# A change to a kernel

A Trainium2 kernel in raw Bass. Each change is traced through the code before it is run; then its result is given, and at the end why.

## The inputs

From the reference program:

~~~python
D_MODEL = 1024
BATCH = 1
SEQ = 512
DEPTH = 2
MEM_LEN = 256
EPS = 1e-6
NEG_INF = -1e30
FORCE_SCORE = 1e4
POOL_WIDTH = D_MODEL // 2
POOL_WINDOWS = (2, 4, 8, 16)
POOL_GROUPS = len(POOL_WINDOWS)
POOL_GROUP_DIM = POOL_WIDTH // POOL_GROUPS
DN_WIDTH = D_MODEL - POOL_WIDTH
DN_HEAD_DIM = 128
DN_HEADS = DN_WIDTH // DN_HEAD_DIM
DN_CONV = 4
DN_CHUNK = 64
A_SIZES = (POOL_WIDTH, DN_WIDTH, DN_WIDTH, DN_WIDTH, DN_WIDTH, DN_HEADS, DN_HEADS)
IN_A_COLS = POOL_WIDTH + 4 * DN_WIDTH + 2 * DN_HEADS
NSA_HEAD_DIM = 64
NSA_HEADS = D_MODEL // NSA_HEAD_DIM
NSA_GROUPS = 4
NSA_REP = NSA_HEADS // NSA_GROUPS
NSA_KV = NSA_GROUPS * NSA_HEAD_DIM
CMP_LEN = 32
CMP_STRIDE = 16
CMP_HIDDEN = 2 * NSA_HEAD_DIM
SLC_LEN = 64
SLC_TOP = 16
WINDOW = 512
NSA_QBLOCK = 32
C_SIZES = (D_MODEL, NSA_KV, NSA_KV, NSA_KV, NSA_KV, NSA_KV, NSA_KV, 3 * NSA_HEADS)
IN_C_COLS = D_MODEL + 6 * NSA_KV + 3 * NSA_HEADS
XA_HEADS = 4
XA_HEAD_DIM = D_MODEL // XA_HEADS
FF_DIM = 4 * D_MODEL
def setup_inputs(seed=0):
    out = dict(first_inputs(seed))
    for name, value in second_inputs(seed + 1).items():
        if name != "x":
            out[name + "_2"] = value
    return out
def setup_inputs(seed=0):
    import zlib
    import numpy as np
    out = dict(_drawn_inputs(seed))
    spreads = {}
    factors = {'c_pe_k': 8.0,
     'xa_ln': 8.0,
     'xa_mem_ln': 4.777,
     'a_q_gain_2': 8.0,
     'a_k_gain_2': 8.0,
     'a_sinks_2': 8.0,
     'b_conv_b_2': 8.0,
     'c_gamma_2': 8.0}
    for name, (base, spread) in spreads.items():
        noise = np.random.default_rng([zlib.crc32(name.encode()), seed]).standard_normal(out[name].shape)
        drawn = base * np.exp(spread * noise) if base else spread * noise
        out[name] = jnp.asarray(drawn.astype(out[name].dtype))
    for name, factor in factors.items():
        out[name] = (out[name] * factor).astype(out[name].dtype)
    return out
~~~

## The kernel

This version passes the check below. Parts that the changes do not touch are left out, as marked.

~~~python
from contextlib import ExitStack
import concourse.bass as bass
from concourse import mybir
F32 = mybir.dt.float32
U32 = mybir.dt.uint32
ALU = mybir.AluOpType
ACT = mybir.ActivationFunctionType
AX = mybir.AxisListType
P = 128
D = 1024
KB = D // P
T1 = 512
# ... lines 13 to 18 left out
NT2 = (T2 + P - 1) // P
# ... lines 20 to 29 left out
LIN = {}
# ... lines 31 to 33 left out
    LIN[_n] = dict(tiles=_tiles, ks=_ks, T=_T, tile0=_tile, unit0=_unit, units=_units)
# ... lines 35 to 37 left out
def evacuated(name):
    return 2 + LIN[name]["unit0"] + LIN[name]["units"]
# ... lines 40 to 47 left out
CONST_AT = {}
# ... lines 49 to 58 left out
PARAM_AT = {}
# ... lines 60 to 64 left out
NARROW = {"beta": (0, 4), "alpha": (4, 4), "nsa_gate": (8, 48), "ig": (56, 8), "fg": (64, 8)}
# ... lines 66 to 68 left out
NORM = {}
def _norm(name, per, groups):
    global _b, _g
    before = list(NORM.values())[-1]["group0"] if NORM else 0
    NORM[name] = dict(per=per, groups=groups, block0=_b, group0=_g, index=len(NORM), before=before)
# ... lines 74 to 78 left out
for _l in range(2):
    if _l:
        _norm("c", 8, 1)
    _norm(f"mem{_l}", 8, 1)
    _norm(f"xa{_l}", 8, 1)
    _norm(f"ff{_l}", 8, 1)
_norm("final", 8, 1)
_norm("A0", 8, 1)
_norm("A0_qk", 1, 10)
_norm("B", 8, 1)
_norm("B_h", 2, 8)
_norm("C", 8, 1)
# ... lines 91 to 96 stand in the diff
    return NORM[name]["index"] + 1
def spread_before(name):
    return sum(N["groups"] for N in NORM.values() if N["groups"] > 1 and N["index"] < NORM[name]["index"])
def pieces(t0):
    h = T2 // 2
    return [(c, max(t0, c * h), (c + 1) * h) for c in range(2) if max(t0, c * h) < (c + 1) * h]
def pair(view, T):
    return view if T <= 512 else view.rearrange("p (c t) -> p c t", c=2)
def build(nc, x_in, mem_in, meta_in, w_tiles, w_narrow, w_cmp, consts, pick_halves, params, out, stop=None):
    ctx = ExitStack()
    with ctx:
        def sb(name, shape, dt=F32):
            return ctx.enter_context(nc.sbuf_tensor(name, shape, dt))
        def sem(name):
            return ctx.enter_context(nc.semaphore(name))
        resid = sb("resid", [P, KB, T2])
        xn = sb("xn", [P, KB * T2])
        ring = [sb(f"ring{j}", [P, KB, NTW]) for j in range(2)]
        Z = sb("Z", [P, 32 * T2])
        AUX = sb("AUX", [P, 20 * T2])
        SCR = sb("SCR", [P, 12 * T2])
# ... lines 118 to 121 left out
        PL = ctx.enter_context(nc.psum_tensor("PL", [P, 4, 512], F32))
        PX = ctx.enter_context(nc.psum_tensor("PX", [P, 4, 512], F32))
        def K(name, a=0, b=None):
            at, w = CONST_AT[name]
            return cst[:, at + a:at + (w if b is None else b)]
        def K2(name, width):
            at = CONST_AT[name][0]
            return cst[:, at:at + width]
        def Q(name, a=0, b=None):
            at, w = PARAM_AT[name]
            return par[:, at + a:at + (w if b is None else b)]
        def blocks(buf, T, at=0, n=None):
            n = (buf.shape[1] // T - at) if n is None else n
            return buf[:, at * T:(at + n) * T].rearrange("p (b t) -> p b t", t=T)
        Z1, Z2 = blocks(Z, T1, 0, 32), blocks(Z, T2, 0, 32)
        X1, X2 = blocks(xn, T1, 0, 8), blocks(xn, T2, 0, 8)
        A1, A2 = blocks(AUX, T1, 0, 20), blocks(AUX, T2, 0, 20)
        S1, S2 = blocks(SCR, T1, 0, 12), blocks(SCR, T2, 0, 12)
# ... lines 140 to 145 stand in the diff
        ring_in = [sem("ring_in0"), sem("ring_in1")]
        lin_done = sem("lin_done")
        psum_free = sem("psum_free")
        ff_hid = sem("ff_hid")
        gate_done = sem("gate_done")
        norm_sq = sem("norm_sq")
# ... lines 152 to 157 stand in the diff
        act_step = sem("act_step")
        t_ps = sem("t_ps")
        t_sb = sem("t_sb")
        mile = sem("mile")
        amile = sem("amile")
        pick_in = sem("pick_in")
        pads = sem("pads")
# ... lines 165 to 172 left out
        o_done = sem("o_done")
# ... lines 174 to 184 left out
        hg_kt, hg_ktsb, hg_o, hg_osb, hg_ds, hg_st = (
            sem(n) for n in ("hg_kt", "hg_ktsb", "hg_o", "hg_osb", "hg_ds", "hg_st"))
# ... lines 187 to 190 left out
        N_S, N_BANK = 4, 3
# ... lines 192 to 256 left out
        vpad_a = Z[:, 20 * T2:20 * T2 + 3840].rearrange("p (k g c) -> p k g c", k=5, g=4)
# ... lines 258 to 279 left out
        JOBS, job0, group0 = {}, {}, {}
# ... lines 281 to 318 left out
        pick64 = AUX[0:20, 0:1280]
# ... lines 320 to 327 left out
        ML_USES = ["row", "row", "piece"]
# ... lines 329 to 332 left out
        def ml_bank(n, kind="row"):
            at = [i for i, k in enumerate(ML_USES) if k == kind][n - 1]
            return PX[:, at % 2, :]
        def last_of_half(j, c):
            return j == max(J for J, C, _a, _e in ML_PIECES if C == c)
        AC = AUX[:, 0:8 * T2].rearrange("p (h t) -> p h t", h=8)
# ... lines 339 to 347 left out
        def psb(Pt, b, T):
            return Pt[:, b, 0:T] if T <= 512 else Pt[:, b:b + 2, 0:T // 2]
        def halves(T):
            return [(0, 0, T)] if T <= 512 else [(0, 0, T // 2), (1, T // 2, T)]
        def norm_spec(name):
            L = lambda n, i, w=8: [Q(n, w * i + b, w * i + b + 1) for b in range(w)]
            r1b, r2b = [res1[:, b, :] for b in range(8)], [resid[:, b, :] for b in range(8)]
            x1b, x2b = [X1[:, b, :] for b in range(8)], [X2[:, b, :] for b in range(8)]
            if name == "a":
                return r1b, x1b, L("a_ln", 0), 1.0 / D, T1
# ... lines 358 to 364 stand in the diff
            if name == "final":
                return r1b, r1b, L("final_ln", 0), 1.0 / D, T1
            if name in ("A0", "B", "C", "A1"):
                return r2b, x2b, L("norm_gain", ("A0", "B", "C", "A1").index(name)), 1.0 / D, T2
            if name == "dn_qk":
                bl = [A1[:, b, :] for b in range(8)]
                return bl, bl, [float(P) ** -0.5] * 4 + [1.0] * 4, 1.0, T1
            if name == "dn_o":
                bl = [A1[:, 4 + b, :] for b in range(4)]
                return bl, bl, [Q("o_norm")] * 4, 1.0 / P, T1
            if name in ("A0_qk", "A1_qk"):
                i = int(name[1])
                bl = [Z2[:, b, :] for b in range(10)]
                return bl, bl, [Q("q_gain", i, i + 1)] * 8 + [Q("k_gain", i, i + 1)] * 2, 1.0 / 64, T2
            if name == "B_h":
                bl = [Z2[:, 16 + b, :] for b in range(16)]
                return bl, bl, L("b_h_gain", 0, 16), 1.0 / 256, T2
            if name == "C_o":
                bl = [Z2[:, b, :] for b in range(8)]
                return bl, bl, L("c_o_gain", 0), 1.0 / P, T2
        def evac(name):
            if name in ("a_in", "c_in"):
                return "copy", Z1[:, 0:20, :]
            if name in ("a_out", "c_out", "xo0", "xo1", "f20", "f21"):
                return "add", res1
            if name[:2] == "xk":
                return "copy", xk
            if name[:2] == "xv":
                return "copy", xv
            if name[:2] == "xq":
                return "copy", Z1[:, 0:8, :]
            if name[:2] == "f1":
                return "relu2", Z1
            if name in ("A0_in", "A1_in"):
                return "copy", Z2[:, 0:12, :]
            if name in ("B_in", "C_in"):
                return "copy", Z2
            if name in ("A0_z", "A1_z"):
                return "gate", Z2[:, 12:20, :]
            if name in ("B_og", "B_z"):
                return "gate", Z2[:, 16:32, :]
            if name == "C_z":
                return "gate", Z2[:, 0:8, :]
            return "add", resid
        def lin_src(name):
            T = LIN[name]["T"]
            if name[:2] in ("xk", "xv"):
# ... lines 412 to 417 stand in the diff
                return Z2[:, 12:20, :]
            if name == "B_out":
                return Z2[:, 16:32, :]
            if name == "C_out":
                return Z2[:, 0:8, :]
            return X2
        LAYERS = ["delta", "mem0", "ff0", "nsa", "mem1", "ff1", "final", "win0", "mlstm", "hgrn", "win1"]
        if stop is not None:
            LAYERS = LAYERS[:LAYERS.index(stop) + 1]
        LAST_LIN = {"delta": "a_out", "mem0": "xo0", "ff0": "f20", "nsa": "c_out", "mem1": "xo1", "ff1": "f21",
                    "final": "f21", "win0": "A0_out", "mlstm": "B_out", "hgrn": "C_out", "win1": "A1_out"}
        last_tile = LIN[LAST_LIN[LAYERS[-1]]]["tile0"] + LIN[LAST_LIN[LAYERS[-1]]]["tiles"]
        def layer_done(k):
# ... lines 431 to 436 stand in the diff
            def load(n, j):
                sp.dma_start(ring[j][:], w_tiles[bass.ds(n, 1)].rearrange("a p (k n) -> (a p) k n", k=KB)
                             ).then_inc(ring_in[j], 16)
            load(0, 0)
            load(1, 1)
            with sp.Fori(1, last_tile // 2) as i:
                for j in range(2):
                    sp.wait_ge(lin_done, 4 * i + 2 * j - 2)
                    load(2 * i + j, j)
            s, v = layer_done(len(LAYERS) - 1)
# ... lines 447 to 450 left out
        def _(pe):
            nt = [0]
            def t_step():
# ... lines 454 to 457 left out
                return PX[:, n % 4, :]
            def norm(name, ready=()):
                src, dst, gain, inv, T = norm_spec(name)
                N = NORM[name]
                G = N["groups"]
                at = 2 * (N["index"] % 2)
# ... lines 464 to 469 stand in the diff
                if name in ("A0_qk", "A1_qk"):
                    rows, lhs, pick = 2 * G, lambda b: K("sum_row64", 18 - 2 * b, 38 - 2 * b), pick64
                elif G > 1:
                    rows, lhs, pick = G, lambda b: K("sum_row", 7 - b // N["per"], 7 - b // N["per"] + G), K("pick")
                for b in range(n_blocks):
                    bb = N["block0"] + b
                    pe.wait_ge(norm_sq, bb + 1)
                    for c, a, e in halves(T):
                        mm = pe.matmul(PX[0:rows, at + c, 0:e - a], lhs(b), sq_buf[:, bb % 4, a:e],
                                       start=b == 0, stop=b == n_blocks - 1)
                    mm.then_inc(norm_sq_used, 1)
                if G == 1:
                    return
                pe.wait_ge(norm_rows, rooted(name))
                if name in ("A0_qk", "A1_qk"):
                    pe.wait_ge(pick_in, 16 * (int(name[1]) + 1))
                for g in range(G):
                    if g >= 2:
                        pe.wait_ge(norm_done, N["group0"] + g - 1)
                    for c, a, e in halves(T):
                        mm = pe.matmul(PX[:, 2 * (g % 2) + c, 0:e - a], pick[0:rows, P * g:P * g + P],
                                       std_buf[0:rows, N["index"] % 2, a:e], start=True, stop=True)
                    mm.then_inc(norm_bc, 1)
            def linear(name, ready):
                L = LIN[name]
                T, ks = L["T"], L["ks"]
                src = lin_src(name)
                for s, v in ready:
                    pe.wait_ge(s, v)
                step = max(2, ks)
                with pe.Fori(0, L["tiles"] // step) as i:
                    for t in range(step):
                        kc = t % ks
                        pe.wait_ge(ring_in[t % 2], (L["tile0"] // 2 + t // 2 + 1) * 16 + i * (8 * step))
                        for h in range(2):
                            if kc == 0:
                                pe.wait_ge(psum_free, L["unit0"] + 2 * (t // ks) + h + 1 + i * (2 * step // ks))
                            for k in range(KB):
                                for c, a, e in halves(T):
                                    mm = pe.matmul(PL[:, 2 * h + c, 0:e - a], ring[t % 2][:, k, P * h:P * h + P],
                                                   src[:, KB * kc + k, a:e],
                                                   start=kc == 0 and k == 0, stop=kc == ks - 1 and k == KB - 1)
                            mm.then_inc(lin_done, 1)
            def attention(name):
# ... lines 514 to 533 left out
                def values(n):
# ... lines 535 to 537 left out
                    if job["first"] and G >= 2:
                        pe.wait_ge(o_done, G - 1)
# ... lines 540 to 555 left out
            def delta():
                norm("a")
                linear("a_in", [(norm_done, normed("a"))])
                for name in ("beta", "alpha"):
                    at, w = NARROW[name]
# ... lines 561 to 569 left out
                pe.wait_ge(norm_done, normed("dn_qk"))
# ... lines 571 to 652 left out
            def memory(l, before):
                norm(f"mem{l}")
                linear(f"xk{l}", [(norm_done, normed(f"mem{l}"))])
                linear(f"xv{l}", [])
                norm(f"xa{l}")
                linear(f"xq{l}", [(norm_done, normed(f"xa{l}"))])
                pe.wait_ge(norm_std, rooted(f"xa{l}"))
                pe.wait_ge(psum_free, evacuated(f"xq{l}"))
# ... lines 661 to 666 left out
                attention(f"mem{l}")
                linear(f"xo{l}", [(o_done, group0[f"mem{l}"] + 16)])
            def feed_forward(l):
                norm(f"ff{l}")
                linear(f"f1{l}", [(norm_done, normed(f"ff{l}"))])
                linear(f"f2{l}", [(ff_hid, 32 * (l + 1))])
            def nsa():
                norm("c")
# ... lines 675 to 680 stand in the diff
                pe.wait_ge(psum_free, evacuated("c_in"))
                for blk in (8, 9, 10, 11):
                    ps = t_step()
                    pe.matmul(ps, K("half_swap"), Z1[:, blk, :], start=True, stop=True).then_inc(t_ps, 1)
                pe.wait_ge(t_sb, nt[0])
                pe.wait_ge(cmp_in, 16)
                for x in range(2):
# ... lines 688 to 702 left out
                for blk in (12, 16):
                    for b in range(2):
                        ps = t_step()
                        pe.matmul(ps, K("half_swap"), Z1[:, blk + b, :], start=True, stop=True).then_inc(t_ps, 1)
# ... lines 707 to 718 left out
            def window(i):
                n = f"A{i}"
                norm(n)
                linear(n + "_in", [(norm_done, normed(n))])
                pe.wait_ge(psum_free, evacuated(n + "_in"))
                norm(n + "_qk")
                pe.wait_ge(norm_done, normed(n + "_qk"))
                for b in range(10):
# ... lines 727 to 729 left out
                    for c, a, e in halves(T2):
                        mm = pe.matmul(PX[:, 2 * (r % 2) + c, 0:e - a], K("rope_swap"), Z2[:, b, a:e], start=True, stop=True)
                    mm.then_inc(rope_ps, 1)
                pe.wait_ge(rope_sb, 10 * i + 10)
                for j in range(NT2):
                    w = min(P, T2 - P * j)
                    ps = t_step()
                    for b in range(2):
                        mm = pe.transpose(ps[0:w, P * b:P * b + P], Z2[:, 10 + b, P * j:P * j + w], ident)
                    mm.then_inc(t_ps, 1)
                for b in range(2):
                    for c, a, e in halves(T2):
# ... lines 742 to 753 stand in the diff
                        ps = t_step()
                        for k in range(KB):
                            mm = pe.matmul(ps[0:w, 0:e - a], nar[:, k, at:at + w], X2[:, k, a:e], start=k == 0, stop=k == KB - 1)
                        mm.then_inc(t_ps, 1)
                pe.wait_ge(psum_free, evacuated("B_in"))
                for j in range(NT2):
# ... lines 760 to 767 left out
                for j in range(NT2):
# ... lines 769 to 829 left out
            def hgrn():
                norm("C")
                linear("C_in", [(norm_done, normed("C"))])
                pe.wait_ge(norm_std, rooted("C"))
                pe.wait_ge(psum_free, evacuated("C_in"))
# ... lines 835 to 868 left out
                def output(h, c):
# ... lines 870 to 873 left out
                    m = NT2 * h + c
                    if m >= 2:
                        pe.wait_ge(hg_osb, m - 1)
                    o = PL[:, 1 + 2 * (m % 2), 0:w]
                    pe.wait_ge(hg_st, (NT2 - 1) * h + c) if m else None
# ... lines 879 to 882 left out
                    if c < NT2 - 1:
                        pe.matmul(PL[:, 2, 0:P], kTt[h % 2][:, c, :], vt_c[:, c, P * h:P * h + P],
                                  start=True, stop=True).then_inc(hg_ds, 1)
                for h in range(8):
                    for v in range(NL):
                        level(h, v)
                        if v == 3:
                            keys_turned(h)
                        if h and 2 <= v < 2 + NT2:
                            output(h - 1, v - 2)
                for c in range(NT2):
# ... lines 894 to 900 stand in the diff
                if layer == "delta":
                    delta()
                elif layer in ("mem0", "mem1"):
                    memory(int(layer[3]), k)
                elif layer in ("ff0", "ff1"):
                    feed_forward(int(layer[2]))
                elif layer == "nsa":
                    nsa()
                elif layer == "final":
                    norm("final")
                elif layer in ("win0", "win1"):
                    window(int(layer[3]))
                elif layer == "mlstm":
                    mlstm()
                else:
                    hgrn()
        @block.scalar
        def _(act):
# ... lines 919 to 921 left out
                ins.then_inc(act_step, 1)
                act.wait_ge(act_step, own[0])
            nt = [0]
            am = [0]
            def t_step():
                n = nt[0]
# ... lines 928 to 943 stand in the diff
                act.activation(pair(std_buf[0:rows, N["index"] % 2, 0:T], T), psb(PX[0:rows], 2 * (N["index"] % 2), T),
                               ACT.Sqrt, scale=inv, bias=K("eps", 0, 1)[0:rows]).then_inc(norm_std, 1)
            def gate(name, func):
                L = LIN[name]
                T = L["T"]
                with act.Fori(0, L["tiles"] // 2) as i:
                    for r in range(4):
                        act.wait_ge(lin_done, 2 * L["tile0"] + r + 1 + i * 4)
                        act.wait_ge(gate_done, GATE0[name] + r - 1 + i * 4)
                        act.activation(pair(gate_tmp[:, r % 2, 0:T], T), psb(PL, 2 * (r % 2), T), func).then_inc(psum_free, 1)
            def attention(name):
                jobs, J0 = JOBS[name], job0[name]
                def exps(n):
# ... lines 957 to 959 left out
                    if job["sink"] is not None:
                        act.activation(es[b][0:nq], Q("sinks", job["sink"], job["sink"] + 1)[0:nq], ACT.Exp,
                                       bias=nm[b][0:nq])
                    if job["tab"] is not None:
                        src, scale = Sbuf[b], -1.0
                    else:
                        src, scale = sc_bank[J % N_BANK], job["scale"]
# ... lines 967 to 991 left out
            def delta(ready):
                norm("a", ready)
                for b in range(12):
                    act.wait_ge(conv_done, b + 1)
                    act.activation(A1[:, b, :], A1[:, b, :], ACT.Silu).then_inc(conv_act, 1)
# ... lines 997 to 1017 left out
                for dst in (ktm, vtm):
                    for c in range(4):
                        ps = t_step()
                        act.activation(dst[:, c], ps.rearrange("p (h d) -> p h d", h=4), ACT.Copy).then_inc(t_sb, 1)
# ... lines 1022 to 1026 left out
                for n in range(len(LEVELS) * 4):
# ... lines 1028 to 1030 left out
                    act.activation(Yb[n % 2], PX[:, n % 2, :].rearrange("p (h d) -> p h d", h=4), ACT.Copy).then_inc(dn_y, 1)
                for c in range(4):
# ... lines 1033 to 1035 left out
                    act.activation(VN, PX[:, 1, :].rearrange("p (h d) -> p h d", h=4), ACT.Copy).then_inc(st_vn, 1)
# ... lines 1037 to 1041 left out
            def memory(l, ready):
                norm(f"mem{l}", ready + [(mem_sem, 16 * (l + 1))])
# ... lines 1044 to 1049 left out
            def nsa(ready):
# ... lines 1051 to 1053 left out
                act.wait_ge(psum_free, evacuated("c_in"))
# ... lines 1055 to 1065 left out
                act.wait_ge(pads, 1)
# ... lines 1067 to 1085 left out
            def window(i, ready):
# ... lines 1087 to 1089 left out
                act.wait_ge(pads, 2 + i)
# ... lines 1091 to 1101 left out
            def mlstm(ready):
                norm("B", ready)
                for b in range(16):
                    act.wait_ge(conv_done, 12 + b + 1)
                    act.activation(Z2[:, b, :], sq_buf[:, b % 4, :], ACT.Silu, bias=Q("b_conv_b", b, b + 1)).then_inc(conv_act, 1)
# ... lines 1107 to 1157 left out
            def hgrn(ready):
# ... lines 1159 to 1162 left out
                for h in range(8):
                    act.wait_ge(psum_free, u0 + 3 + h)
                    act.activation(Z2[:, h, :], Z2[:, h, :], ACT.Silu).then_inc(hg_act, 1)
                for h in range(9):
                    if h < 8:
                        act.wait_ge(psum_free, u0 + 3 + 8 + h)
# ... lines 1169 to 1188 left out
                def output(h, c):
# ... lines 1190 to 1192 left out
                    act.activation(Z2[:, h, P * c:P * c + w], PL[:, 1 + 2 * (m % 2), 0:w], ACT.Copy).then_inc(hg_osb, 1)
# ... lines 1194 to 1218 left out
            act.sem_inc(psum_free, 2)
            act.wait_ge(io_in, 16 * IO_LOADS)
            for k, layer in enumerate(LAYERS):
                ready = [layer_done(k - 1)] if k else []
# ... lines 1223 to 1228 left out
                elif layer == "nsa":
                    nsa(ready)
                elif layer == "final":
                    norm("final", ready)
                elif layer in ("win0", "win1"):
                    window(int(layer[3]), ready)
                elif layer == "mlstm":
                    mlstm(ready)
                else:
                    hgrn(ready)
        @block.vector
        def _(dve):
# ... lines 1241 to 1243 left out
                ins.then_inc(dve_step, 1)
            def step(ins):
                counted(ins)
                dve.wait_ge(dve_step, own[0])
            nmile = [0]
            ntab = [0]
# ... lines 1250 to 1264 stand in the diff
                        rs = psb(PX, 2 * (g % 2), T)
                    for b in range(N["per"]):
                        i = g * N["per"] + b
# ... lines 1268 to 1279 stand in the diff
                per = max(2, ks)
                nu = 2 * per // ks
                if kind != "gate":
                    with dve.Fori(first, L["tiles"] // per) as i:
                        for r in range(nu):
                            dve.wait_ge(lin_done, 2 * (L["tile0"] + (r // 2) * ks + ks - 1) + r % 2 + 1 + i * (2 * per))
# ... lines 1286 to 1297 stand in the diff
                    with dve.Fori(0, L["tiles"] // per) as i:
                        for r in range(nu):
                            dve.wait_ge(psum_free, L["unit0"] + r + 3 + i * nu)
                            d = dst[:, bass.ds(i * nu + r, 1), :].rearrange("p a t -> p (a t)")
                            dve.tensor_tensor(d, d, gate_tmp[:, r % 2, 0:T], ALU.mult).then_inc(gate_done, 1)
            def attention(name):
                jobs, J0, G0 = JOBS[name], job0[name], group0[name]
                def bias_max(n):
                    job, J = jobs[n], J0 + n
                    nq, nk, b = job["nq"], job["nk"], J % N_S
                    if job["slope"] is not None:
# ... lines 1309 to 1313 left out
                    src = sc_bank[J % N_BANK][0:nq, 0:nk]
                    if job["tab"] is not None:
# ... lines 1316 to 1318 left out
                        dve.tensor_tensor_reduce(Sbuf[b][0:nq, 0:nk], job["tab"][0:nq], src, -job["scale"], first,
                                                 ALU.add, ALU.min, nm[b][0:nq]).then_inc(sc_max, 1)
# ... lines 1321 to 1333 left out
                def output(n):
# ... lines 1335 to 1341 left out
                    ins.then_inc(o_done, 1)
# ... lines 1343 to 1356 left out
            def delta():
                norm("a")
                wa, wb = A1[:, 12:16, :], A1[:, 16:20, :]
                def window_sum(lv):
                    src, dst = [(Z1[:, 0:4, :], wa), (wa, wb), (wb, wa), (wa, wb)][lv]
# ... lines 1362 to 1364 left out
                def mean_less_input(g):
                    w, win = (wa, wb)[g % 2][:, g, :], 2 << g
# ... lines 1367 to 1369 left out
                for u in range(LIN["a_in"]["units"]):
                    copy_out("a_in", u)
                    dve.wait_ge(psum_free, LIN["a_in"]["unit0"] + 3 + u)
# ... lines 1373 to 1419 left out
                def invert(n):
# ... lines 1421 to 1424 left out
                    dve.tensor_tensor(Um[:, c], Um[:, c], v(PL[:, 2 * (n % 2) + 1, :]), ALU.subtract).then_inc(dn_inv, 1)
# ... lines 1426 to 1451 left out
                dve.wait_ge(norm_done, normed("dn_o"))
                mark(dve.tensor_tensor(X1[:, 4:8, :], A1[:, 4:8, :], Z1[:, 16:20, :], ALU.mult))
                linear("a_out")
            def window(i):
# ... lines 1456 to 1459 left out
                for b in range(10):
# ... lines 1461 to 1465 left out
                    dve.tensor_tensor(Z2[:, b, :], Z2[:, b, :], tmp, ALU.add).then_inc(rope_sb, 1)
# ... lines 1467 to 1472 left out
            def mlstm():
                norm("B")
                for b in range(16):
                    copy_out("B_in", b)
                    dve.wait_ge(psum_free, LIN["B_in"]["unit0"] + 3 + b)
# ... lines 1478 to 1490 left out
                dve.wait_ge(t_sb, STEPS_BY["mlstm"])
# ... lines 1492 to 1516 left out
                for h in range(8):
                    D = Dbuf[h % 2]
# ... lines 1519 to 1547 left out
            def hgrn():
# ... lines 1549 to 1590 left out
                dve.wait_ge(t_sb, STEPS_BY["hgrn"])
                NL = len(LEVELS)
                def ends(h):
                    if h >= 2:
                        dve.wait_ge(hg_kt, h - 1)
                        dve.wait_ge(hg_o, NT2 * (h - 1))
                    A = AC[:, h, 0:T1].rearrange("p (c t) -> p c t", t=P)
                    dve.tensor_tensor(kD[h % 2][:, 0:T1].rearrange("p (c t) -> p c t", t=P),
                                      A[:, :, P - 1:P].broadcast_to([P, 4, P]), A, ALU.subtract).then_inc(hg_end, 1)
# ... lines 1600 to 1624 left out
                def fill(h, v):
# ... lines 1626 to 1628 left out
                    if v == 0:
                        if h >= 2:
                            dve.wait_ge(hg_o, NT2 * (h - 1))
                        counted(dve.tensor_tensor(att[:, 0:4, :], ps, K("ident").rearrange("p (a t) -> p a t", a=1)
                                                  .broadcast_to([P, 4, P]), ALU.mult))
                        dve.tensor_tensor(att[0:META, 4, 0:META], PX[0:META, 2 * (m % 2) + 1, 0:META],
                                          K("ident")[0:META, 0:META], ALU.mult).then_inc(hg_att, 1)
# ... lines 1636 to 1647 left out
                def state(h, c):
                    dve.wait_ge(hg_ds, (NT2 - 1) * h + c + 1)
                    if c == 0:
                        dve.tensor_copy(SH[0], PL[:, 2, 0:P]).then_inc(hg_st, 1)
                    else:
                        dve.wait_ge(hg_st, (NT2 - 1) * h + c)
                        dve.scalar_tensor_tensor(SH[c % 2], SH[(c - 1) % 2], eA[:, h, c:c + 1], PL[:, 2, 0:P],
                                                 ALU.mult, ALU.add).then_inc(hg_st, 1)
# ... lines 1656 to 1683 left out
            for layer in LAYERS:
                if layer == "delta":
                    delta()
                elif layer in ("mem0", "mem1"):
# ... lines 1688 to 1691 left out
                    norm(f"xa{l}")
                    linear(f"xq{l}")
                    attention(layer)
                    linear(f"xo{l}")
                elif layer in ("ff0", "ff1"):
                    norm(layer)
                    linear(f"f1{layer[2]}")
                    linear(f"f2{layer[2]}")
                elif layer == "nsa":
                    norm("c")
                    linear("c_in")
                    attention("nsa")
                    linear("c_out")
                elif layer == "final":
                    norm("final")
                elif layer in ("win0", "win1"):
                    window(int(layer[3]))
                elif layer == "mlstm":
                    mlstm()
                else:
# ... lines 1712 to 1738 stand in the diff
    c = {}
    c["ident"] = np.eye(P)
    c["ones"] = np.ones((P, P))
    c["rope_swap"] = (p[None, :] == (p // 64 * 64 + (p % 64 + 32) % 64)[:, None])
    c["half_swap"] = (p[None, :] == ((p + 64) % P)[:, None])
    d = np.arange(512)[None, :] - 384 - p[:, None]
    c["causal_dist"] = np.where(d <= 0, d, NEG)
# ... lines 1746 to 1754 left out
    inv = (np.float32(10000.0) ** (-np.arange(32, dtype=np.float32) / np.float32(32))).astype(np.float32)
    ang = (np.arange(T2, dtype=np.float32)[None, :] * inv[p % 32][:, None]).astype(np.float32)
# ... lines 1757 to 1764 left out
    halves = np.concatenate([np.arange(20)[:, None] == 2 * b + p[None, :] // 64 for b in range(10)], axis=1)
    return (np.ascontiguousarray(np.concatenate([np.asarray(c[n], np.float32) for n, _ in CONSTS], axis=1)),
            halves.astype(np.float32))
def kernel(**inputs):
# ... lines 1769 to 1772 left out
    def tiles(w):
# ... lines 1774 to 1811 left out
    consts, pick_halves = _constants()
# ... lines 1813 to 1822 left out
~~~

## The check

Each version is built for the chip and then run in the instruction-level simulator with its race detector on. The run must end, and the outputs must be finite and agree with the reference within bounds. A version can fail by a data race, a semaphore race, a deadlock, NaN or inf, wrong values, a read of memory that it has not written, or a refusal by the build. The simulator fills memory that was never written with NaN and refuses most reads of bytes that still belong to an earlier tile. The race detector takes semaphore waits and drains, with what follows from them, as order. Queue order serves between TensorE's matmuls and transposes, except in the row-tile case below; on another engine it does not order a compute instruction's write after an earlier compute instruction's read, whatever the distance. It also counts as data races, when nothing orders them, two engines on one PSUM bank and 32-partition quadrant, reads included; two matmuls from different row tiles of one tiling mode into one bank and quadrant; and two Pool instructions in which different Q7 cores both read or both write the same 16 partitions, the cores being counted from each operand's start partition. A wait on an engine's compute instruction covers its earlier compute instructions. Most reads of SBUF or PSUM bytes last written under another tensor's name are refused, padding included.

## Change 1, to the kernel above

~~~diff
--- before.py
+++ after.py
@@ -91,6 +91,15 @@
 _norm("C_o", 1, 8)
 _norm("A1", 8, 1)
 _norm("A1_qk", 1, 10)
+PREPARED_IN = {"mem0": "a_out", "xa0": "xv0", "ff0": "xo0", "c": "f20", "mem1": "c_out", "xa1": "xv1", "ff1": "xo1",
+               "A0": None, "B": "A0_out", "C": "B_out", "A1": "C_out"}
+SCALED_BY = {"xk0": "mem0", "xv0": "mem0", "xq0": "xa0", "f10": "ff0", "c_in": "c", "xk1": "mem1", "xv1": "mem1",
+             "xq1": "xa1", "f11": "ff1", "A0_in": "A0", "B_in": "B", "C_in": "C", "A1_in": "A1"}
+LAYER_OF = {"mem0": "mem0", "xa0": "mem0", "ff0": "ff0", "c": "nsa", "mem1": "mem1", "xa1": "mem1", "ff1": "ff1",
+            "A0": "win0", "B": "mlstm", "C": "hgrn", "A1": "win1"}
+WHOLE = {"c": "c_in", "A0": "A0_in", "B": "B_in", "C": "C_in", "A1": "A1_in"}
+def whole(name):
+    return list(WHOLE).index(name) + 1
 def normed(name):
     return NORM[name]["group0"] + NORM[name]["groups"]
 def rooted(name):
@@ -140,6 +149,7 @@
         res1 = resid[:, :, META:T2]
         ident = K("ident")
         sq_buf, std_buf, gate_tmp = S2[:, 4:8], S2[:, 8:10], S2[:, 10:12]
+        acc_buf = S2[:, 0, :]
         io_in = sem("io_in")
         mem_sem = sem("mem_sem")
         cmp_in = sem("cmp_in")
@@ -152,6 +162,7 @@
         norm_sq_used = sem("norm_sq_used")
         norm_std = sem("norm_std")
         norm_rows = sem("norm_rows")
+        xn_whole = sem("xn_whole")
         norm_bc = sem("norm_bc")
         norm_done = sem("norm_done")
         dve_step = sem("dve_step")
@@ -358,7 +369,7 @@
             if name == "c":
                 return r1b, x1b, L("c_ln", 0), 1.0 / D, T1
             if name[:2] in ("xa", "ff"):
-                return r1b, x1b, L(name[:2] + "_ln", int(name[2])), 1.0 / D, T1
+                return r1b, x1b if name[:2] == "xa" else [A1[:, 8 + b, :] for b in range(8)], L(name[:2] + "_ln", int(name[2])), 1.0 / D, T1
             if name[:3] == "mem":
                 return ([memx[:, b, :] for b in range(8)], [memn[:, b, :] for b in range(8)],
                         L("xa_mem_ln", int(name[3])), 1.0 / D, MEM)
@@ -412,6 +423,8 @@
                 return memn
             if name[:2] == "f2":
                 return Z1
+            if name[:2] == "f1":
+                return A1[:, 8:16, :]
             if T == T1:
                 return X1
             if name in ("A0_out", "A1_out"):
@@ -431,6 +444,10 @@
             if LAYERS[k] == "final":
                 return norm_done, normed("final")
             return psum_free, evacuated(LAST_LIN[LAYERS[k]])
+        PREPARES = {host: n for n, host in PREPARED_IN.items() if host and LAYER_OF[n] in LAYERS}
+        def factors(name):
+            T = norm_spec(name)[-1]
+            return std_buf[:, NORM[name]["index"] % 2, 0:T]
         block = ctx.enter_context(nc.Block())
         @block.sync
         def _(sp):
@@ -464,6 +481,12 @@
                 pe.wait_ge(t_sb, nt[0]) if nt[0] else None
                 if N["index"] >= 2:
                     pe.wait_ge(norm_std, N["index"] - 1)
+                if name in PREPARED_IN:
+                    pe.wait_ge(norm_sq_used, N["block0"] + 7)
+                    for c, a, e in halves(T):
+                        mm = pe.matmul(PX[:, at + c, 0:e - a], K("ones"), acc_buf[:, a:e], start=True, stop=True)
+                    mm.then_inc(norm_sq_used, 1)
+                    return
                 n_blocks = N["per"] * G
                 if G == 1:
                     rows, lhs = P, lambda b: K("ones")
@@ -675,6 +698,7 @@
                 linear("c_in", [(norm_done, normed("c"))])
                 at, w = NARROW["nsa_gate"]
                 ps = t_step()
+                pe.wait_ge(xn_whole, whole("c"))
                 for k in range(KB):
                     mm = pe.matmul(ps[0:w, 0:T1], nar[:, k, at:at + w], X1[:, k, :], start=k == 0, stop=k == KB - 1)
                 mm.then_inc(t_ps, 1)
@@ -742,12 +766,13 @@
                         ps = t_step()
                         pe.matmul(ps[:, 0:e - a], K("half_swap"), Z2[:, 8 + b, a:e], start=True, stop=True).then_inc(t_ps, 1)
                 attention(f"win{i}")
-                linear(n + "_z", [(o_done, group0[f"win{i}"] + 40)])
+                linear(n + "_z", [(o_done, group0[f"win{i}"] + 40), (xn_whole, whole(n))])
                 linear(n + "_out", [(gate_done, GATE0[n + "_z"] + 8)])
             def mlstm():
                 norm("B")
                 linear("B_in", [(norm_done, normed("B"))])
                 pe.wait_ge(norm_std, rooted("B"))
+                pe.wait_ge(xn_whole, whole("B"))
                 for name in ("ig", "fg"):
                     at, w = NARROW[name]
                     for c, a, e in halves(T2):
@@ -894,7 +919,7 @@
                     output(7, c)
                 pe.wait_ge(hg_st, (NT2 - 1) * 8)
                 norm("C_o")
-                linear("C_z", [(norm_done, normed("C_o")), (hg_osb, NT2 * 8)])
+                linear("C_z", [(norm_done, normed("C_o")), (xn_whole, whole("C")), (hg_osb, NT2 * 8)])
                 linear("C_out", [(gate_done, GATE0["C_z"] + 8)])
             pe.wait_ge(io_in, 16 * IO_LOADS)
             for k, layer in enumerate(LAYERS):
@@ -928,16 +953,37 @@
                 nt[0] += 1
                 act.wait_ge(t_ps, n + 1)
                 return PX[:, n % 4, :]
-            def norm(name, ready):
-                src, dst, gain, inv, T = norm_spec(name)
-                N = NORM[name]
-                for s, v in ready:
-                    act.wait_ge(s, v)
+            def squares(N, src, T):
                 for b in range(N["per"] * N["groups"]):
                     bb = N["block0"] + b
                     if bb >= 4:
                         act.wait_ge(norm_sq_used, bb - 3)
                     act.activation(sq_buf[:, bb % 4, 0:T], src[b], ACT.Square).then_inc(norm_sq, 1)
+            def norm(name, ready):
+                src, dst, gain, inv, T = norm_spec(name)
+                N = NORM[name]
+                if name in PREPARED_IN:
+                    host = PREPARED_IN[name]
+                    if host is None:
+                        for s, v in ready:
+                            act.wait_ge(s, v)
+                    else:
+                        act.wait_ge(lin_done, 2 * LIN[host]["tile0"] + 1)
+                    if N["block0"]:
+                        act.wait_ge(norm_sq_used, N["block0"])
+                    if name[:3] == "mem":
+                        act.wait_ge(mem_sem, 16 * (int(name[3]) + 1))
+                    for b in range(8):
+                        if host is not None and name[:2] not in ("me", "xa"):
+                            act.wait_ge(psum_free, LIN[host]["unit0"] + 3 + b)
+                        if b >= 5:
+                            act.wait_ge(norm_sq_used, N["block0"] + b - 4)
+                        sq = sq_buf[:, (N["block0"] + b) % 4, 0:T] if b else acc_buf[:, 0:T]
+                        act.activation(sq, src[b], ACT.Square).then_inc(norm_sq, 1)
+                else:
+                    for s, v in ready:
+                        act.wait_ge(s, v)
+                    squares(N, src, T)
                 act.wait_ge(norm_sq_used, N["block0"] + N["per"] * N["groups"])
                 act.wait_ge(norm_done, N["before"]) if N["before"] else None
                 rows = P if N["groups"] == 1 else 20 if "_qk" in name and name[0] == "A" else N["groups"]
@@ -1250,15 +1296,37 @@
             def mark(ins):
                 ins.then_inc(mile, 1)
                 nmile[0] += 1
+            def add_squares(name, b):
+                N, T = NORM[name], norm_spec(name)[-1]
+                dve.wait_ge(norm_sq, N["block0"] + b + 1)
+                if b >= 2:
+                    dve.wait_ge(norm_sq_used, N["block0"] + b - 1)
+                dve.tensor_tensor(acc_buf[:, 0:T], acc_buf[:, 0:T], sq_buf[:, (N["block0"] + b) % 4, 0:T],
+                                  ALU.add).then_inc(norm_sq_used, 1)
+            def prepare(name, b):
+                src, dst, gain, inv, T = norm_spec(name)
+                ins = dve.tensor_scalar(dst[b], src[b], gain[b], None, ALU.mult)
+                if b == 7:
+                    ins.then_inc(norm_done, 1)
+                if b >= 2:
+                    add_squares(name, b - 1)
+                if b == 7:
+                    add_squares(name, 7)
             def norm(name):
                 src, dst, gain, inv, T = norm_spec(name)
                 N = NORM[name]
                 rows = P if N["groups"] == 1 else 20 if "_qk" in name and name[0] == "A" else N["groups"]
                 rs = std_buf[0:rows, N["index"] % 2, 0:T]
+                if name in PREPARED_IN and PREPARED_IN[name] is None:
+                    dve.wait_ge(norm_done, normed("final"))
+                    for b in range(8):
+                        prepare(name, b)
                 dve.wait_ge(norm_std, rooted(name))
                 dve.reciprocal(rs, rs).then_inc(norm_rows, 1)
                 if N["groups"] == 1:
                     dve.wait_ge(norm_rows, rooted(name))
+                if name in PREPARED_IN:
+                    return
                 for g in range(N["groups"]):
                     if N["groups"] > 1:
                         dve.wait_ge(norm_bc, spread_before(name) + g + 1)
@@ -1268,12 +1336,39 @@
                         o, x = (dst[i], src[i]) if N["groups"] == 1 else (pair(dst[i], T), pair(src[i], T))
                         ins = dve.scalar_tensor_tensor(o, x, gain[i], rs, ALU.mult, ALU.mult)
                     ins.then_inc(norm_done, 1)
+            def from_psum(name, d, ps):
+                kind, by = evac(name)[0], SCALED_BY.get(name)
+                f = pair(factors(by), LIN[name]["T"]) if by else None
+                if kind == "add":
+                    ins = dve.tensor_tensor(d, d, ps, ALU.add)
+                elif kind == "relu2":
+                    ins = dve.scalar_tensor_tensor(d, ps, 0.0, f, ALU.max, ALU.mult)
+                elif by:
+                    ins = dve.tensor_tensor(d, ps, f, ALU.mult)
+                else:
+                    ins = dve.tensor_scalar(d, ps, 1.0, None, ALU.mult)
+                ins.then_inc(psum_free, 1)
             def copy_out(name, u):
                 L = LIN[name]
-                dve.wait_ge(lin_done, 2 * L["tile0"] + u + 1)
-                dve.tensor_scalar(pair(evac(name)[1][:, u, :], L["T"]), psb(PL, 2 * (u % 2), L["T"]), 1.0, None,
-                                  ALU.mult).then_inc(psum_free, 1)
+                dve.wait_ge(lin_done, 2 * (L["tile0"] + (u // 2) * L["ks"] + L["ks"] - 1) + u % 2 + 1)
+                from_psum(name, pair(evac(name)[1][:, u, :], L["T"]), psb(PL, 2 * (u % 2), L["T"]))
+            def linear_preparing(name):
+                nxt = PREPARES[name]
+                own_source = nxt[:3] != "mem"
+                for u in range(8):
+                    copy_out(name, u)
+                    if own_source:
+                        dve.wait_ge(psum_free, LIN[name]["unit0"] + 3 + u)
+                        prepare(nxt, u)
+                    elif u >= 4:
+                        if u == 4:
+                            dve.wait_ge(mem_sem, 16 * (int(nxt[3]) + 1))
+                        for b in (2 * u - 8, 2 * u - 7):
+                            prepare(nxt, b)
             def linear(name, first=0):
+                if name in PREPARES:
+                    linear_preparing(name)
+                    return
                 L = LIN[name]
                 kind, dst = evac(name)
                 T, ks = L["T"], L["ks"]
@@ -1286,12 +1381,8 @@
                             d = dst[:, bass.ds(i * nu + r, 1), :]
                             d = d.rearrange("p a t -> p (a t)") if T <= 512 else d.rearrange("p a (c t) -> p (a c) t", c=2)
                             ps = psb(PL, 2 * (r % 2), T)
-                            if kind == "add":
-                                dve.tensor_tensor(d, d, ps, ALU.add).then_inc(psum_free, 1)
-                            elif kind == "copy":
-                                dve.tensor_scalar(d, ps, 1.0, None, ALU.mult).then_inc(psum_free, 1)
-                            else:
-                                dve.tensor_scalar(d, ps, 0.0, None, ALU.max).then_inc(psum_free, 1)
+                            from_psum(name, d, ps)
+                            if kind == "relu2":
                                 dve.wait_ge(psum_free, L["unit0"] + 3 + r + i * nu)
                                 dve.tensor_tensor(d, d, d, ALU.mult).then_inc(ff_hid, 1)
                 elif kind == "gate":
@@ -1712,27 +1803,42 @@
                     hgrn()
         @block.gpsimd
         def _(pool):
+            def finish_norm(name):
+                L = LIN[WHOLE[name]]
+                dst = norm_spec(name)[1]
+                pool.wait_ge(lin_done, 2 * (L["tile0"] + L["tiles"]))
+                pool.wait_ge(norm_rows, rooted(name))
+                for d in dst:
+                    ins = pool.tensor_tensor(d, d, factors(name), ALU.mult)
+                ins.then_inc(xn_whole, 1)
             if "mem0" in LAYERS:
                 pool.wait_ge(mile, 4)
                 pool.dma_start(memx, mem_in).then_inc(mem_sem, 16)
             if "nsa" in LAYERS:
+                pool.wait_ge(norm_rows, rooted("mem0"))
                 pool.wait_ge(norm_done, normed("mem0"))
                 pool.dma_start(w1, w_cmp).then_inc(cmp_in, 16)
                 pool.wait_ge(psum_free, evacuated("f20"))
                 nc.gpsimd.memset(vpad_s, 0.0)
                 nc.gpsimd.memset(vpad_w, 0.0)
                 nc.gpsimd.memset(cvpad, 0.0).then_inc(pads, 1)
+                finish_norm("c")
             if "mem1" in LAYERS:
                 pool.wait_ge(o_done, group0["nsa"] + 32)
                 pool.dma_start(memx, mem_in).then_inc(mem_sem, 16)
-            if "win0" in LAYERS:
-                pool.wait_ge(norm_done, normed("final"))
-                pool.dma_start(pick64, pick_halves).then_inc(pick_in, 16)
-                nc.gpsimd.memset(vpad_a, 0.0).then_inc(pads, 1)
-            if "win1" in LAYERS:
-                pool.wait_ge(psum_free, evacuated("C_out"))
-                pool.dma_start(pick64, pick_halves).then_inc(pick_in, 16)
-                nc.gpsimd.memset(vpad_a, 0.0).then_inc(pads, 1)
+            for i in range(2):
+                if f"win{i}" in LAYERS:
+                    if i == 0:
+                        pool.wait_ge(norm_done, normed("final"))
+                    else:
+                        pool.wait_ge(psum_free, evacuated("C_out"))
+                    pool.dma_start(pick64, pick_halves).then_inc(pick_in, 16)
+                    nc.gpsimd.memset(vpad_a, 0.0).then_inc(pads, 1)
+                    finish_norm(f"A{i}")
+                if i == 0 and "mlstm" in LAYERS:
+                    finish_norm("B")
+                if i == 0 and "hgrn" in LAYERS:
+                    finish_norm("C")
 def _constants():
     import numpy as np
     p = np.arange(P)
~~~

### Trace

1. The hunks in order.
- Tables: `PREPARED_IN` (norm to host linear), `SCALED_BY`, `LAYER_OF`, `WHOLE`, `whole()`.
- `acc_buf = S2[:, 0, :]` in SCR; new semaphore `xn_whole`.
- The "ff" norm destination and f1 source move from X1 to `A1[:, 8:16, :]`.
- `PREPARES` and `factors(name)`, the view of `std_buf[:, index % 2]`.
- PE norm: one ones-matmul over `acc_buf` after `norm_sq_used >= block0+7`, replacing eight.
- PE waits on `xn_whole` before the nsa gate, A*_z, ig/fg and C_z.
- ScalarE norm: squares start inside the host; block 0 goes to `acc_buf`.
- VectorE: `add_squares`, `prepare`, early return from `norm`, `from_psum`, `linear_preparing`.
- Pool: `finish_norm` multiplies xn in place; one extra `norm_rows` wait before the w1 DMA.

2. Arithmetic. Activations are [feature, token], and the ones-matmul puts each token's sum on all partitions. The factor is therefore per column and commutes with the linear. `relu2` gives max(ps,0)*f, then d*d; f is positive, so this equals the old result. Narrow and gate linears are absent from `SCALED_BY`, so they need scaled xn, which `finish_norm` supplies. B_og and B_z come after the ig/fg wait. The values agree.

3. `norm_sq_used` count. VectorE adds b=1..7 give 7 and the PE matmul gives 1, total 8, matching `block0` steps. With base B: add 1 waits `norm_sq >= B+2`; add 2 also waits `norm_sq_used >= B+1`, so the in-place accumulator is ordered; add 7 waits B+6. PE waits B+7. Could increments from two engines meet a wait in either order? PE's eighth follows all seven adds, and ScalarE starts only at `norm_sq_used >= N["block0"]`, so the adds follow the previous norm's last. No ambiguity remains.

4. sq_buf slots. b=1..3 use slots B+1..B+3, and b=4 uses slot B, which block 0 left free. b=5 rewrites b=1's slot after `norm_sq_used >= B+1`, that is add 1; b=7 waits B+3. A following ordinary norm waits bb-3, at least as strict. `acc_buf` is rewritten only after the previous PE read, through the wait for B. mlstm's convolution also uses sq_buf, but `norm("B")` on VectorE waits `norm_std`, behind the PE matmul and every add.

5. Host loop, u = 0, 4, 7, for ff0 in xo0. `copy_out` waits lin_done, adds into resid, and psum_free becomes unit0+3+u (2 initially). VectorE waits for that before `prepare` reads resid; ScalarE waits `unit0 + 3 + b`. At u=4, add 3 waits for ScalarE's square 3, which needs only unit 3's evacuation, already done. At u=7 `norm_done` rises, then adds 6 and 7 run. In the host's loop PE needs only psum_free from VectorE, so no cycle. For f20 with ks=4, u=7 waits 2*(tile0+15)+2, the last increment.
For mem0, units 4..7 prepare pairs (0,1)..(6,7) after `mem_sem`. That DMA waits `mile` 4 or nsa's `o_done`, both earlier than the host's end.

6. A0 has no host. VectorE waits norm_done of final and prepares all eight blocks; ScalarE waits the same through `ready`. Add b waits for square b, which at b>=5 waits for add b-4. It progresses.

7. Does a factor slot die early? `norm_done` no longer means that factors are consumed. Indices: mem0 3, xa0 4, ff0 5, c 6, mem1 7, xa1 8, ff1 9, final 10, A0 11, A0_qk 12, B 13, B_h 14, C 15, C_o 16, A1 17. Slot 1 of A0 is rewritten by B's Sqrt, after adds that VectorE issues in A0_out. A0_out follows A0_z, and A0_z waited `xn_whole`, so Pool's reads are finished. B to C and C to A1 go through xn_whole 3 and 4; c to xa1 through 1. Within VectorE, ff0's Sqrt needs adds issued after xv0's evacuations. Each rewrite is ordered by a semaphore chain.

8. PX banks. PE now starts a linear before the Sqrt has read PX; linears use PL. The next PX writer matters: the Trainium skill's PSUM page says an unsynchronised same-bank access is an error. memory and hgrn/mlstm wait `norm_std, rooted(...)`; xa uses banks 0-1 against mem's 2-3. nsa's gate waits xn_whole, and Pool had waited `norm_rows`. A0_qk waits `evacuated(n + "_in")`, whose evacuation used the reciprocal. Each is closed.

9. Destinations. xa0 writes X1 during xv0, whose source is memn; X1's last reader, a_out, precedes it on PE with completion counted in lin_done. ff0 writes A1 while xo0 reads X1, hence the move. B writes X2 during A0_out, which reads Z2[12:20]; C's host reads Z2[16:32]; A1's reads Z2[0:8]. c's host reads Z1. The placements of memx, memn, w1, xk and xv are left out, so overlap with A1[8:16], xn or S2 block 0 cannot be shown either way. By printed order the hosts run after their layer's attention or gating, with the exceptions of xv and of f20, whose layer has neither.

10. Resid write after read on VectorE: `prepare` reads resid, and the next add comes in a later linear. `norm`'s `norm_std` wait lies between them and follows add 7, hence prepare 7. Closed.

11. Pool. `finish_norm` waits lin_done through the `_in` linear (PE reads done) and `norm_rows` (prepare done). All operands start at partition 0, so each Q7 core stays on its own 16 partitions; blocks are disjoint SBUF, legal for GpSimd. Order c, A0, B, C, A1 equals `whole` 1..5, and each wait ends inside its own layer. The w1 DMA now needs norm_rows(mem0), after ScalarE's memx squares, and norm_done, after VectorE's reads.

12. Operands. `tensor_tensor(d, ps, f)` and the relu2 form take one PSUM input. Shapes match: [P,512], [P,256], and for T2 both sides split in two halves by `pair`. The reciprocal precedes each use by `dve.wait_ge(norm_rows, ...)`.

13. Weighing: no printed fault. The riskiest access is Pool's in-place rewrite of xn beside PE, closed by `pool.wait_ge(lin_done, 2 * (L["tile0"] + L["tiles"]))` and the `xn_whole` waits. The remaining risk is the unseen placement of buffers in AUX and SCR. The forecast is a pass.

Verdict before the run: it passes the check (chance of passing: 77 in 100).

### Result

The version passed the check.

## Why change 1 passed

A near version failed with a data race:

~~~text
RaceCondition: Single-core race (core 0)
READ(resid) without proper synchronization with prior op WRITE(resid) which is DVE instruction #1635, but this READ is only synchronized with DVE instructions through #1634.
Prior Instruction I-15272 : DVE TensorScalarPtr wait:S[norm_rows]>=11 out=[dt.float32@resid_set+16:[[4224, 128], [1, 512]]] in=[dt.float32@resid_set+16:[[4224, 128], [1, 512]], dt.float32@par_set+64:[[1069, 128], [1, 1]], dt.float32@SCR_set+4224:[[6336, 128], [1, 512]]] op0=AluOpType.mult reverse0=False op1=AluOpType.mult reverse1=False apply_transpose=False is_tensor_scalar_addr=False is_scalar_tensor_tensor=True is_tensor_tensor_scan=False negate_second_output=False 
[cut]
~~~

From that version to this one:

~~~diff
--- before.py
+++ after.py
@@ -1319,4 +1319,5 @@
                 rs = std_buf[0:rows, N["index"] % 2, 0:T]
                 if name in PREPARED_IN and PREPARED_IN[name] is None:
+                    dve.wait_ge(norm_done, normed("final"))
                     for b in range(8):
                         prepare(name, b)
~~~

The change lets VectorE start A0's gain multiply early. `prepare` reads `resid` before `dve.wait_ge(norm_std, rooted(name))`, and its columns from `META` on were just written by VectorE itself in `norm("final")`, which works in place on `r1b`. The guard is `dve.wait_ge(norm_done, normed("final"))`. Final's increment sits on the last of its eight block writes, so the wait covers all eight.

The near version differs only by lacking that line. Its message names as prior write a DVE instruction waiting `norm_rows` >= 11 with output `resid_set+16`: final's first block write (final has index 10). The read is ordered only through DVE #1634, and the write is #1635. The reader is cut off; it is likely A0's first `prepare` multiply.

In the kernel before the change, VectorE's first A0 read came after `norm_std`. ScalarE had issued its squares only after final's `norm_done` through `ready`, so the chain ScalarE, PE, ScalarE, VectorE ordered it. Prepared early, the read falls outside that chain.

The deciding rule, from the check and the message, is that VectorE queue order does not order this read. The Trainium skill's VectorE page agrees: the DRAIN does not make a same-engine read-after-write safe. The near version on a chip is not run.

The trace in hindsight. The forecast was right. Step 6 decided it by citing "VectorE waits norm_done of final", but it used the wait only for progress. It did not say that the wait orders VectorE's read after VectorE's own write, and step 13 named Pool's rewrite of xn as the riskiest access instead.

Step 8 is false in "xa uses banks 0-1 against mem's 2-3": with T1 = 512 and T at most 512 for mem, `halves` gives one piece, so xa uses bank 0 and mem bank 2. The separation still holds.

Step 9 left the placement of memx, memn, w1, xk and xv open because those lines are left out. The pass settles that doubt for the simulator only.

To carry over. When a read is moved ahead of the wait that used to stand before it, check which semaphore now orders it after the last write, even when both are VectorE instructions in program order.
